# A change to a kernel

A Trainium2 kernel in raw Bass. Each change is traced through the code before it is run; then its result is given, and at the end why.

## The inputs

From the reference program:

~~~python
D_MODEL = 2048
BATCH = 1
SEQ = 512
DEPTH = 1
GLA_HEADS = 4
GLA_KEY_WIDTH = D_MODEL // 2
GLA_VAL_WIDTH = D_MODEL
GLA_DK = GLA_KEY_WIDTH // GLA_HEADS
GLA_DV = GLA_VAL_WIDTH // GLA_HEADS
GLA_GATE_RANK = 16
GLA_GATE_NORMALIZER = 16.0
GLA_CHUNK = 64
CONV_CHANNELS = D_MODEL
CONV_KERNEL = 31
PEER_HEADS = 8
PEER_N_KEYS = 128
PEER_N_EXPERTS = PEER_N_KEYS * PEER_N_KEYS
PEER_DKEY = 256
PEER_HALF = PEER_DKEY // 2
PEER_TOPK = 16
PEER_TOKEN_BLOCK = 128
EPS = 1e-6
IN_SIZES = (GLA_KEY_WIDTH, GLA_KEY_WIDTH, GLA_VAL_WIDTH, GLA_VAL_WIDTH,
            GLA_GATE_RANK, GLA_GATE_RANK, 2 * CONV_CHANNELS, D_MODEL, D_MODEL)
IN_WIDTH = 2 * GLA_KEY_WIDTH + 2 * GLA_VAL_WIDTH + 2 * GLA_GATE_RANK + 2 * CONV_CHANNELS + 2 * D_MODEL
kernel_name = "hybrid_gla_conformer_peer_encoder"
_drawn_inputs = setup_inputs
def setup_inputs(seed: int = 0) -> dict:
    key = jax.random.key(seed)
    ks = jax.random.split(key, 24)
    L, D = DEPTH, D_MODEL
    def nrm(k, shape, scale):
        return jax.random.normal(k, shape, jnp.float32) * scale
    return {
        "x": nrm(ks[0], (BATCH, SEQ, D), 1.0),
        "norm1_g": 1.0 + nrm(ks[1], (L, D), 0.02),
        "w_in": nrm(ks[2], (L, D, IN_WIDTH), D ** -0.5),
        "gla_gk_fwd_w": nrm(ks[3], (L, GLA_GATE_RANK, GLA_KEY_WIDTH), GLA_GATE_RANK ** -0.5),
        "gla_gk_fwd_b": nrm(ks[4], (L, GLA_KEY_WIDTH), 0.1),
        "gla_gk_bwd_w": nrm(ks[5], (L, GLA_GATE_RANK, GLA_KEY_WIDTH), GLA_GATE_RANK ** -0.5),
        "gla_gk_bwd_b": nrm(ks[6], (L, GLA_KEY_WIDTH), 0.1),
        "gla_onorm_g": 1.0 + nrm(ks[7], (L, GLA_HEADS, GLA_DV), 0.02),
        "gla_w_o": nrm(ks[8], (L, GLA_VAL_WIDTH, D), GLA_VAL_WIDTH ** -0.5),
        "conv_w": nrm(ks[9], (L, CONV_KERNEL, CONV_CHANNELS), CONV_KERNEL ** -0.5),
        "conv_b": nrm(ks[10], (L, CONV_CHANNELS), 0.01),
        "conv_ln_g": 1.0 + nrm(ks[11], (L, CONV_CHANNELS), 0.02),
        "conv_ln_b": nrm(ks[12], (L, CONV_CHANNELS), 0.01),
        "conv_w_pw2": nrm(ks[13], (L, CONV_CHANNELS, D), CONV_CHANNELS ** -0.5),
        "w_out": nrm(ks[14], (L, D, D), D ** -0.5),
        "norm2_g": 1.0 + nrm(ks[15], (L, D), 0.02),
        "peer_w_q": nrm(ks[16], (L, D, PEER_HEADS * PEER_DKEY), D ** -0.5),
        "peer_keys": nrm(ks[17], (L, PEER_HEADS, 2, PEER_N_KEYS, PEER_HALF), PEER_HALF ** -0.5),
        "peer_u": nrm(ks[18], (L, PEER_N_EXPERTS, D), D ** -0.5),
        "peer_v": nrm(ks[19], (L, PEER_N_EXPERTS, D), PEER_HEADS ** -0.5),
        "final_norm_g": 1.0 + nrm(ks[20], (D,), 0.02),
    }
def setup_inputs(seed=0):
    import zlib
    import numpy as np
    out = dict(_drawn_inputs(seed))
    spreads = {}
    factors = {'gla_gk_fwd_b': 3.084,
     'gla_gk_bwd_b': 3.06,
     'gla_onorm_g': 46.358,
     'conv_b': 4.042,
     'conv_ln_g': 40.974,
     'conv_ln_b': 80.518,
     'final_norm_g': 23.715,
     'norm2_g': 15.858}
    for name, (base, spread) in spreads.items():
        noise = np.random.default_rng([zlib.crc32(name.encode()), seed]).standard_normal(out[name].shape)
        drawn = base * np.exp(spread * noise) if base else spread * noise
        out[name] = __import__('jax').numpy.asarray(drawn.astype(out[name].dtype))
    for name, factor in factors.items():
        out[name] = (out[name] * factor).astype(out[name].dtype)
    return out
~~~

## The kernel

This version passes the check below. Parts that the changes do not touch are left out, as marked.

~~~python
import concourse.bass as bass
from concourse import mybir
from contextlib import ExitStack
import numpy as np
P = 128
F32 = mybir.dt.float32
U32 = mybir.dt.uint32
I32 = mybir.dt.int32
ALU = mybir.AluOpType
ACT = mybir.ActivationFunctionType
AX = mybir.AxisListType
D = 2048
T = 512
KT = D // P
NB = T // P
# ... lines 16 to 19 left out
RANK = 16
TAPS = 31
PAD = TAPS // 2
EPS = 1e-6
PH = 8
NK = 128
TOP = 16
# ... lines 27 to 30 left out
OV, OOG, OGK = 2048, 4096, 6144
R_N1, R_CB, R_LG, R_LB, R_CW = 0, 1, 2, 3, 4
R_GK = R_CW + TAPS
ROWS = R_GK + 1
# ... lines 35 to 61 left out
UNITS = NB * PH
SIDE = 3 * PH
STEPS = 2 * PH * TOP
US, VS = 2, 4
SLOTS = 4
LAG = 2
# ... lines 68 to 92 left out
class Chain:
    def __init__(self, eng, sem):
        self.eng, self.sem, self.n = eng, sem, 0
    def enter(self):
        self.start = self.n
    def leave(self):
        self.wait()
        self.eng.sem_inc(self.sem, self.start - self.n)
# ... lines 101 to 106 left out
    def step(self, ins):
        self.mark(ins)
        self.wait()
# ... lines 110 to 117 stand in the diff
    with ctx:
        def sb(name, shape, dt=F32):
            return ctx.enter_context(nc.sbuf_tensor(name, shape, dt))
        def sem(name):
            return ctx.enter_context(nc.semaphore(name))
        def view(t, off, *shape):
            n = 1
            for s in shape:
                n *= s
            a = t[:, off:off + n]
            if len(shape) == 2:
                a = a.rearrange("p (a b) -> p a b", b=shape[1])
            elif len(shape) == 3:
                a = a.rearrange("p (a b c) -> p a b c", b=shape[1], c=shape[2])
            return a
        arena_h = sb("arena_h", [P, KT * T])
        arena_o = sb("arena_o", [P, KT * T])
        YB = KT * T
# ... lines 136 to 142 stand in the diff
        ones_d = sb("ones_d", [P, P])
        iota_i = sb("iota_i", [P, TOP], I32)
        iota16 = sb("iota16", [P, TOP])
        cols = sb("cols", [P, KT, ROWS])
        small = sb("small", [P, 64])
        idx_all = sb("idx_all", [P, UNITS + 1, TOP], U32)
        gate_all = sb("gate_all", [P, UNITS, TOP])
        hT = view(arena_h, 0, KT, T)
        h2T = view(arena_h, 0, KT, T)
        oT = view(arena_o, 0, KT, T)
# ... lines 153 to 161 stand in the diff
            for d in shape:
                n *= d
# ... lines 164 to 187 left out
        glow = take(T)
# ... lines 189 to 214 left out
        junk2 = view(arena_h, 0, KT, P)
        qh2 = view(arena_c, SG + 1200, 2, T2)
        junk_h = hT[:, :, 0:P]
        s_2 = view(arena_c, MG, 2, NB2, NK)
        u_row = [view(arena_c, RU + s * D, D) for s in range(US)]
        v_row = [view(arena_c, RV + s * D, D) for s in range(VS)]
        act_u = view(arena_c, SG + 2000, TOP)
        act_g = view(arena_c, SG + 2016, TOP)
        act_w = view(arena_c, SG + 2032, TOP)
        idx_cur = view(arena_c, SG + 2048, 2, TOP).bitcast(U32)
        gbc2 = view(arena_c, MG, D)
        keysT = view(arena_c, MG + 2048, 2 * PH, NK)
        qh0 = view(arena_c, MG, 2, P)
        def topk_work(at, n, **more):
            w, o = {}, at
# ... lines 230 to 246 left out
        assert end <= RU + 5888
        work_1, end = topk_work(SG, 1, cand=view(arena_c, SG + 600, TOP * TOP),
                                cand2=view(arena_c, SG + 856, TOP * TOP),
                                onehot=view(arena_c, SG + 856, 1, TOP, TOP))
        assert end <= SG + 600
        work_2, end = topk_work(SG, NB2, cand=view(arena_c, MG + 512, TOP * TOP),
# ... lines 253 to 290 stand in the diff
        q_mm = sem("q_mm")
        q_ev = sem("q_ev")
# ... lines 293 to 346 left out
        idx_ready = sem("idx_ready")
        u_ready = [sem(f"u_ready{s}") for s in range(US)]
        v_ready = [sem(f"v_ready{s}") for s in range(VS)]
        u_used = sem("u_used")
        v_used = sem("v_used")
        act_done = sem("act_done")
        w_ready = sem("w_ready")
# ... lines 354 to 363 stand in the diff
        fin_sum = sem("fin_sum")
        fin_ms = sem("fin_ms")
        fin_root = sem("fin_root")
        fin_y = sem("fin_y")
        out_done = sem("out_done")
        block = ctx.enter_context(nc.Block())
        x_d = x[0].rearrange("(b p) d -> b p d", p=P)
        out_d = out[0].rearrange("(b p) d -> b p d", p=P)
        def block_of(a, b):
            return a[:, :, bass.ds(b * P, P)]
        def by_tile(a):
            return a.rearrange("p (k j) -> p k j", j=P)
        def slot_all(n):
            return wring[:, (n % RING) * TILE:(n % RING + 1) * TILE]
        def w_tile(n):
            return view(wring, (n % RING) * TILE, KT, P)
        def w_quart(n):
# ... lines 381 to 388 stand in the diff
            def loads(n, i, per, w, at, count):
                for m in range(count):
                    load(n + m, i, per, piece(w, at + m))
            with sp.Fori(0, HEADS) as h:
                loads(0, h, HEAD_TILES, w_in, h * 2 + WQ, 2)
                loads(2, h, HEAD_TILES, w_in, h * 2 + WK, 2)
# ... lines 395 to 431 left out
            for b in range(NB - 1):
                sp.wait_ge(fin_y, b + 1)
                sp.dma_start(by_tile(out_d[b]), block_of(x2, b)).then_inc(out_done, 16)
            for half in range(2):
                part = slice(half * (D // 2), (half + 1) * (D // 2))
                sp.wait_ge(fin_y, NB + half)
                sp.dma_start(out_d[NB - 1][:, part], y_last[:, part]).then_inc(out_done, 16)
            sp.wait_ge(out_done, 16 * (NB + 1))
        @block.gpsimd
        def _(pool):
            G = nc.gpsimd
            G.memset(ident[:], 0.0).then_inc(const_step, 1)
            pool.wait_ge(const_step, 1)
# ... lines 445 to 450 stand in the diff
                            pattern=[[1, P]], channel_multiplier=-1).then_inc(consts, 1)
            G.memset(reset, 1.0).then_inc(const_step, 1)
            pool.wait_ge(const_step, 3)
            G.memset(reset.rearrange("p (c t) -> p c t", t=P)[:, :, 0:1], 0.0).then_inc(consts, 1)
# ... lines 455 to 493 stand in the diff
                for n in range(4):
                    act.wait_ge(q_mm, h * 4 + (n + 1))
                    dst = qT[:, n, :] if n < 2 else kT[:, n - 2, :]
                    A(dst, ps[n][:], ACT.Copy, scale=DK ** -0.5 if n < 2 else 1.0).then_inc(q_ev, 1)
                for u in range(4):
# ... lines 499 to 503 left out
                    A(t_abs, t_abs, ACT.Exp, scale=-1.0).then_inc(z_exp, 1)
# ... lines 505 to 507 left out
                    A(t_e, t_d, ACT.Exp, scale=1.0 / 16 if fwd else -1.0 / 16).then_inc(z_dec, 1)
                    A(dec[:, u, 0:3], dif[:, 0:3], ACT.Exp, scale=1.0 / 16).then_inc(z_dec, 1)
# ... lines 510 to 557 left out
            def ln_out(ln, t, lo, hi):
                A(cv[:, t, lo:hi], cv[:, t, lo:hi], ACT.Silu, bias=cols[:, t, R_LB:R_LB + 1],
                  scale=cols[:, t, R_LG:R_LG + 1]).then_inc(ln["act"], 1)
# ... lines 561 to 600 left out
            def expert(U, k, dotted=u_used, ahead=US):
                one = slice(k, k + 1)
                act.wait_ge(dotted, U * TOP + (k + 1 + ahead))
                A(act_g[:, one], act_u[:, one], ACT.Gelu).then_inc(act_done, 1)
                act.wait_ge(act_done, U * TOP + (k + 1))
                A(act_w[:, one], act_g[:, one], ACT.Copy, scale=gate_all[:, bass.ds(U, 1), k]).then_inc(w_ready, 1)
# ... lines 607 to 631 left out
            def beside(s):
# ... lines 633 to 678 left out
                if s // TOP >= PH - 1 and s % TOP == EXP_AT:
                    first = s // TOP + 1
# ... lines 681 to 706 left out
            for s in range(STEPS):
                expert(s // TOP, s % TOP)
# ... lines 709 to 718 stand in the diff
                    if k == EXP_AT:
                        exponentials(U + 1, 1, work_2)
                    if k == SCORES_AT - 1:
                        queries_out(U + 2, 0, NB2, qh2)
                    if k == SCORES_AT:
                        act.wait_ge(s_free, U + 2)
# ... lines 725 to 728 left out
            def final_sums(blocks):
                for b in blocks:
                    A(sq_f, block_of(x2, b), ACT.Square, accum_out=small[:, 48 + b:49 + b]).then_inc(fin_sum, 1)
                    act.wait_ge(fin_sum, b + 1)
            def final_roots(blocks):
                for b in blocks:
                    act.wait_ge(fin_ms, b + 1)
                    A(small[:, 56 + b:57 + b], small[:, 52 + b:53 + b], ACT.Sqrt).then_inc(fin_root, 1)
            def two_units(i, after):
# ... lines 738 to 750 stand in the diff
                def after(n):
# ... lines 752 to 757 left out
            def gains_load():
                act.wait_ge(mix1_free, PH + 1)
                act.dma_start(gbc_f, final_g.rearrange("(a d) -> a d", a=1).broadcast_to([P, D])).then_inc(gbc_in, 16)
# ... lines 761 to 768 left out
        def _(dve):
            V = nc.vector
            chain = Chain(dve, dve_chain)
            def mean_square(dst, src, n):
                return V.tensor_scalar(small[:, dst:dst + 1], small[:, src:src + 1], 1.0 / n, EPS, ALU.mult, ALU.add)
            def inverse(dst, src):
                return V.reciprocal(small[:, dst:dst + 1], small[:, src:src + 1])
            for p in pair.values():
                dve.sem_inc(p["use"], 2)
            dve.sem_inc(og0["used"], 4)
            dve.sem_inc(og1["used"], 4)
            for o in (out0, out1):
                dve.sem_inc(o["free"], 2)
            dve.sem_inc(out2["free"], 4)
# ... lines 783 to 803 stand in the diff
                chain.enter()
                for u in range(4):
                    d, m = u // 2, u % 2
                    bias = cols[:, bass.ds(h * MT + (8 * d + m), 1), R_GK]
                    dve.wait_ge(z_exp, h * 8 + (2 * u + 1))
                    chain.step(V.tensor_scalar(t_l, ps[4 + u][:], bias, 0.0, ALU.add, ALU.min))
# ... lines 810 to 813 left out
                    src = b3
                    if d:
                        chain.step(V.tensor_tensor(t_l, t_b, t_l, ALU.subtract))
                        src = t_l.rearrange("p (c t) -> p c t", t=P)
# ... lines 818 to 873 left out
            with dve.Fori(0, KT // 4) as i:
                chain.enter()
                for m in range(2):
# ... lines 877 to 882 left out
                    for r in range(TAPS):
                        for t in range(2):
# ... lines 885 to 890 left out
                            else:
                                chain.wait(but=1)
                                ins = V.scalar_tensor_tensor(dst, upad0[:, t, r:r + P], tap, dst, ALU.mult, ALU.add)
# ... lines 894 to 1061 left out
            def conv1(j, first, end):
                for n in range(first, end):
# ... lines 1064 to 1069 left out
                    else:
                        chain.wait(but=1)
                        ins = V.scalar_tensor_tensor(dst, upad1[:, m, r:r + T1], tap, dst, ALU.mult, ALU.add)
# ... lines 1073 to 1112 left out
            def beside(s):
# ... lines 1114 to 1163 left out
                if s in RES2_AT:
                    g = RES2_AT.index(s)
                    if g == 0:
                        dve.wait_ge(x_in[2], 32)
                        dve.wait_ge(x_in[3], 32)
                    for b in range(2):
                        dve.wait_ge(out2["mm"], 2 * g + b + 1)
                        dst = x2[:, 4 * g:4 * g + 4, (2 + b) * P:(3 + b) * P]
                        V.tensor_tensor(dst, by_tile(ps[2 * (g % 2) + b][:]), dst, ALU.add).then_inc(out2["free"], 1)
# ... lines 1173 to 1175 left out
                if NORM2_AT + 2 <= s < NORM2_AT + 4:
                    dve.wait_ge(gbc_in, 64)
# ... lines 1178 to 1184 stand in the diff
                topk = None
                if U >= PH - 1:
                    head = U - (PH - 1)
                    topk = parts_beside(topk_1(head) if head < PH else topk_2(0), 1 if head else FIND_AT)
                for k in range(TOP):
                    s = U * TOP + k
                    if s >= LAG:
                        add_row((s - LAG) // TOP, (s - LAG) // P, (s - LAG) % TOP)
                    dot(U, s // P, k)
                    beside(s)
                    if topk:
# ... lines 1196 to 1224 stand in the diff
                unit(U, 2, parts_beside(topk_2(U - (2 * PH - 1)), 0))
                chain.leave()
            def hand_over(k):
# ... lines 1228 to 1235 stand in the diff
                    mean_square(52 + b, 48 + b, D).then_inc(fin_ms, 1)
            def final_scale(blocks):
                for b in blocks:
                    dve.wait_ge(fin_root, b + 1)
                    chain.step(inverse(60 + b, 56 + b))
                    V.scalar_tensor_tensor(block_of(x2, b), block_of(x2, b), small[:, 60 + b:61 + b],
                                           by_tile(gbc_f), ALU.mult, ALU.mult).then_inc(fin_y, 1)
            def two_units(b, lu, after):
# ... lines 1244 to 1259 stand in the diff
                        ins.then_inc(mix_free, 1)
                        dve.wait_ge(mix_free, lu + (m + 3))
# ... lines 1262 to 1275 left out
            dve.wait_ge(fin_root, NB)
            chain.step(inverse(60 + NB - 1, 56 + NB - 1))
            for half in range(2):
                part = slice(half * (D // 2), (half + 1) * (D // 2))
                V.scalar_tensor_tensor(by_tile(y_last[:, part]),
                                       x2[:, half * (KT // 2):(half + 1) * (KT // 2), (NB - 1) * P:T],
                                       small[:, 60 + NB - 1:60 + NB], by_tile(gbc_f[:, part]),
                                       ALU.mult, ALU.mult).then_inc(fin_y, 1)
        @block.tensor
        def _(pe):
            M = nc.tensor.matmul
            def transposes(banks_first, n_banks, src, done, ready):
                for g in range(n_banks):
                    ready(g)
                    for q in range(4):
                        last = nc.tensor.transpose(ps[(banks_first + g) % 8][:, q * P:q * P + P],
                                                   src(4 * g + q), ident[:])
                    last.then_inc(done, 1)
            def tile_ready(n, i=None, per=0):
                if i is None:
                    pe.wait_ge(w_in_slot[n % RING], 16 * (n // RING + 1))
                else:
# ... lines 1298 to 1313 stand in the diff
                             start=k == 0, stop=k == KT - 1)
                    if k == 0:
                        last.then_inc(w_used, 1)
                return last
            with pe.Fori(0, HEADS) as h:
# ... lines 1319 to 1325 stand in the diff
                    M(ps[4 + u][:], gkw[rank, (u % 2) * P:(u % 2) * P + P], glow[rank, :],
                      start=True, stop=True).then_inc(z_mm, 1)
                pe.wait_ge(q_ev, h * 4 + 4)
                for s in range(4):
                    tile_ready(4 + s, h, HEAD_TILES)
                    for k in range(QUART):
                        kk = s * QUART + k
                        for b in range(NB):
                            last = M(ps[b][:], hT[:, kk, b * P:b * P + P], w_quart(s)[:, k, :],
                                     start=kk == 0, stop=kk == KT - 1)
                            if k == 0 and b == 0:
                                last.then_inc(w_used, 1)
                            if kk == KT - 1:
                                last.then_inc(v_mm, 1)
                pe.wait_ge(z_qk, h * 4 + 4)
                pe.wait_ge(v_ev, h * 4 + 4)
                for u in range(4):
                    for c in range(NB):
                        last = nc.tensor.transpose(ps[u][:, c * P:c * P + P],
# ... lines 1345 to 1353 left out
                def scores(c):
                    if c >= 2:
                        pe.wait_ge(sc_done, h * 4 + (c - 1))
                    for d in range(2):
                        for m in range(MT):
                            last = M(ps[4 + c % 2][:, d * P:d * P + P], km[:, d, m, c * P:c * P + P],
                                     qm[:, d, m, c * P:c * P + P], start=m == 0, stop=m == MT - 1)
                    last.then_inc(sc_mm, 1)
                def heads_out(c):
# ... lines 1363 to 1365 left out
                    for q in range(4):
                        last = nc.tensor.transpose(ps[2 + c % 2][:, q * P:q * P + P],
# ... lines 1368 to 1371 left out
                for c in range(NB):
# ... lines 1373 to 1390 left out
                    for n, (lhs, rhs) in enumerate(terms):
                        last = M(ps[6 + c % 2][:], lhs, rhs, start=n == 0, stop=n == len(terms) - 1)
# ... lines 1393 to 1397 left out
            def two_tiles(first, i, per, act_in, bank, lo, hi):
                for m in range(2):
                    tile_ready(first + m, i, per)
                    last = project(first + m, act_in, bank, lo, hi, m * (hi - lo))
# ... lines 1402 to 1452 left out
                def ready(g):
                    if b * 4 + g >= 8:
                        pe.wait_ge(n2_ev, b * 4 + g - 7)
# ... lines 1456 to 1513 left out
            for t in range(KT):
                last = M(ps[0][:, 0:T1], ones_d[:], cv[:, t, P:T], start=t == 0, stop=t == KT - 1)
# ... lines 1516 to 1549 left out
            def products(i, heads):
                for m in range(2):
                    for k in range(TOP):
# ... lines 1553 to 1564 stand in the diff
                        if 0 <= first < 2 * KT:
                            for step in range(first, first + QUERY_STEP):
                                c, kk = step // KT, step % KT
                                if kk == 0:
                                    tile_ready(SB_WQ2 + 4 + 2 * m + c, i, 4)
                                last = M(ps[c][:, 0:T2], w_tile(2 * m + c)[:, kk, :], h2T2[:, kk, :],
                                         start=kk == 0, stop=kk == KT - 1)
                                if kk == 0:
                                    last.then_inc(w_used, 1)
                                if kk == KT - 1:
                                    last.then_inc(pq_mm, 1)
# ... lines 1576 to 1581 left out
            with pe.Fori(0, (UNITS - SIDE) // 2) as i:
                for n in range(2 * TOP):
                    m, k = n // TOP, n % TOP
# ... lines 1585 to 1598 stand in the diff
def in_quarters(w):
    n = w.shape[1] // 512
    return np.ascontiguousarray(w.reshape(4, QUART, P, n, 512).transpose(3, 0, 2, 1, 4)).reshape(4 * n, P, QUART * 512)
def laid_out(inputs):
    w_in = inputs["w_in"][0]
    out = dict(inputs)
# ... lines 1605 to 1620 stand in the diff
    import concourse.bacc as bacc
# ... lines 1622 to 1625 left out
    inputs = laid_out({name: np.asarray(a) for name, a in inputs.items()})
# ... lines 1627 to 1634 left out
~~~

## The check

Each version is built for the chip and then run in the instruction-level simulator with its race detector on. The run must end, and the outputs must be finite and agree with the reference within bounds. A version can fail by a data race, a semaphore race, a deadlock, NaN or inf, wrong values, a read of memory that it has not written, or a refusal by the build. The simulator fills memory that was never written with NaN and refuses most reads of bytes that still belong to an earlier tile. The race detector takes semaphore waits and drains, with what follows from them, as order. Queue order serves between TensorE's matmuls and transposes, except in the row-tile case below; on another engine it does not order a compute instruction's write after an earlier compute instruction's read, whatever the distance. It also counts as data races, when nothing orders them, two engines on one PSUM bank and 32-partition quadrant, reads included; two matmuls from different row tiles of one tiling mode into one bank and quadrant; and two Pool instructions in which different Q7 cores both read or both write the same 16 partitions, the cores being counted from each operand's start partition. A wait on an engine's compute instruction covers its earlier compute instructions. Most reads of SBUF or PSUM bytes last written under another tensor's name are refused, padding included.

## Change 1, to the kernel above

~~~diff
--- before.py
+++ after.py
@@ -110,8 +110,8 @@
 def hold(eng, sem, value, passed):
     eng.wait_ge(sem, value)
     eng.sem_inc(passed, 1)
-def hybrid_block(nc, x, x_t, col_rows, w_in, w_v, w_gk, gk_f_w, gk_b_w, onorm_g, w_o, w_pw2, w_out, norm2_g, w_q,
-                 keys, u_tab, v_tab, final_g, out):
+def hybrid_block(nc, x, norm1_g, w_in, w_v, w_gk, gk_f_w, gk_f_b, gk_b_w, gk_b_b, onorm_g, w_o, conv_w, conv_b,
+                 ln_g, ln_b, w_pw2, w_out, norm2_g, w_q, keys, uv_tab, final_g, out):
     def piece(w, at):
         return w[bass.ds(at, 1)].rearrange("a p f -> p (a f)")
     ctx = ExitStack()
@@ -136,7 +136,6 @@
         YB = KT * T
         RU, RV, MG = YB, YB + US * D, YB + (US + VS) * D
         SG = MG + 4096
-        RX = RU + SLOTS * D
         arena_c = sb("arena_c", [P, SG + 2080])
         wring = sb("wring", [P, RING * TILE])
         ident = sb("ident", [P, P])
@@ -153,9 +152,10 @@
         x2 = view(arena_o, 0, KT, T)
         cv = view(arena_c, 0, KT, T)
         h2 = view(arena_c, 0, KT, T)
-        sq_x = view(arena_c, 0, KT, T)
-        rstd_x = view(arena_c, SG, T)
-        wgk = view(arena_c, SG + T, KT, 32 + RANK)
+        xb = view(arena_c, 0, NB, D)
+        sq_x = view(arena_c, 8192, D)
+        rows = arena_c[0:ROWS, 10240:10240 + D]
+        wgk = view(arena_c, 12800, KT, 32 + RANK)
         o_ = [0]
         def take(*shape):
             n = 1
@@ -253,38 +253,39 @@
                                 cand2=view(arena_c, MG + 768, TOP * TOP),
                                 onehot=view(arena_c, MG + 1024, NB2, TOP, TOP))
         assert end <= SG + 1200
-        diag1 = view(arena_c, MG + 1536, VS, P)
-        u3_row = [view(arena_h, 0, D), view(arena_h, D, D), view(arena_c, RU, D), view(arena_c, RU + D, D)]
-        u2_row = [view(arena_h, s * D, D) for s in range(SLOTS)]
-        v2_row = [view(arena_c, RU + s * D, D) for s in range(SLOTS)]
-        diag = view(arena_c, RX, SLOTS, P)
-        act_u2 = view(arena_c, RX + 512, 2, TOP)
-        act_g2 = view(arena_c, RX + 544, 2, TOP)
-        act_w2 = view(arena_c, RX + 576, 2, TOP)
+        diag1 = view(arena_c, MG + 1536, SLOTS, P)
+        uv_row = [view(arena_h, 0, 2 * D)] + [view(arena_c, RU + s * 2 * D, 2 * D) for s in range(SLOTS - 1)]
         idx_cur2 = view(arena_c, SG + 1760, 2, TOP).bitcast(U32)
-        gbc_f = view(arena_c, MG, D)
+        diag = view(arena_h, 2 * D, SLOTS, P)
+        act_u2 = view(arena_h, 2 * D + 512, 2, TOP)
+        act_g2 = view(arena_h, 2 * D + 544, 2, TOP)
+        act_w2 = view(arena_h, 2 * D + 576, 2, TOP)
+        gbc_f = view(arena_h, 3 * D, D)
         sq_f = view(arena_c, MG + 2048, KT, P)
         y_last = view(arena_h, 0, D)
         ps = [ctx.enter_context(nc.psum_tensor(f"bank{n}", [P, 512], F32)) for n in range(8)]
         const_step = sem("const_step")
         consts = sem("consts")
         x_in = [sem(f"x_in{b}") for b in range(NB)]
-        cols_in = sem("cols_in")
+        rows_in = sem("rows_in")
+        cols_tr = sem("cols_tr")
+        cols_done = sem("cols_done")
         small_in = sem("small_in")
         gkw_in = sem("gkw_in")
         gbc_in = sem("gbc_in")
         wgk_in = sem("wgk_in")
+        wgk_gap = sem("wgk_gap")
         w_in_slot = [sem(f"w_slot{s}") for s in range(RING)]
         w_used = sem("w_used")
         dve_chain = sem("dve_chain")
         sp_passed = sem("sp_passed")
         pool_passed = sem("pool_passed")
         dve_passed = sem("dve_passed")
-        n1_sq = sem("n1_sq")
         n1_sum = sem("n1_sum")
-        n1_mm = sem("n1_mm")
         n1_ms = sem("n1_ms")
         n1_root = sem("n1_root")
+        n1_xn = sem("n1_xn")
+        n1_tr = sem("n1_tr")
         n1_done = sem("n1_done")
         glow_mm = sem("glow_mm")
         glow_done = sem("glow_done")
@@ -354,10 +355,9 @@
         diag1_ready = sem("diag1_ready")
         mix1_free = sem("mix1_free")
         idx2_ready = sem("idx2_ready")
-        u2_ready = [sem(f"u2_ready{s}") for s in range(SLOTS)]
-        v2_ready = [sem(f"v2_ready{s}") for s in range(SLOTS)]
-        u2_used = sem("u2_used")
-        v2_used = sem("v2_used")
+        uv_ready = [sem(f"uv_ready{s}") for s in range(SLOTS)]
+        dotted2 = sem("dotted2")
+        uv_used = sem("uv_used")
         act2_done = sem("act2_done")
         diag_ready = sem("diag_ready")
         mix_free = sem("mix_free")
@@ -381,8 +381,10 @@
             return view(wring, (n % RING) * TILE, QUART, 512)
         @block.sync
         def _(sp):
-            for c in range(4):
-                sp.dma_start(hT[:, 4 * c:4 * c + 4, :], x_t[:, 4 * c:4 * c + 4, :]).then_inc(x_in[c], 16)
+            for b in range(NB):
+                sp.dma_start(xb[:, b, :], x_d[b]).then_inc(x_in[b], 16)
+            for d in range(2):
+                sp.dma_start(wgk[:, :, 32 * d:32 * d + RANK], w_gk[d]).then_inc(wgk_in, 16)
             def load(n, i, per, src):
                 hold(sp, w_used, i * per + (n + 1), sp_passed)
                 sp.dma_start(slot_all(n), src).then_inc(w_in_slot[n % RING], 16)
@@ -445,6 +447,7 @@
             G.affine_select(out=ident[:], in_=ident[:], compare_op=ALU.not_equal, fill=1.0, base=0,
                             pattern=[[-1, P]], channel_multiplier=1).then_inc(consts, 1)
             G.memset(ones_d[:], 1.0 / D).then_inc(consts, 1)
+            G.memset(wgk[:, :, RANK:32], 0.0).then_inc(wgk_gap, 1)
             G.memset(causal, 1.0).then_inc(const_step, 1)
             pool.wait_ge(const_step, 2)
             G.affine_select(out=causal, in_=causal, compare_op=ALU.is_ge, fill=0.0, base=0,
@@ -455,39 +458,53 @@
             G.iota(iota_i[:], pattern=[[1, TOP]], base=0, channel_multiplier=0).then_inc(const_step, 1)
             pool.wait_ge(const_step, 4)
             G.tensor_copy(iota16[:], iota_i[:]).then_inc(consts, 1)
-            def gathers(turns, idx_sem, idx, u_rows, u_sems, u_free, u_first, v_rows, v_sems, v_free, v_first, first=0):
-                with pool.Fori(0, turns) as i:
+            with pool.Fori(0, PH) as i:
+                for m in range(2):
+                    hold(pool, idx_ready, i * 2 + (m + 1), pool_passed)
+                    for k in range(TOP):
+                        n = m * TOP + k
+                        at = bass.IndirectOffsetOnAxis(ap=idx_cur[:, m, k:k + 1], axis=0)
+                        hold(pool, u_used, i * 2 * TOP + (n + 1), pool_passed)
+                        s = n % US
+                        pool.indirect_dma_start(out=u_row[s], out_offset=None, in_=uv_tab[:, 0:D], in_offset=at)\
+                            .then_inc(u_ready[s], 16)
+                        hold(pool, v_used, i * 2 * TOP + (n + 1), pool_passed)
+                        s = n % VS
+                        pool.indirect_dma_start(out=v_row[s], out_offset=None, in_=uv_tab[:, D:2 * D], in_offset=at)\
+                            .then_inc(v_ready[s], 16)
+            def pair_gathers(idx_sem, idx, idx_first, first):
+                with pool.Fori(0, PH // 2) as i:
                     for m in range(2):
-                        hold(pool, idx_sem, i * 2 + (first + m + 1), pool_passed)
+                        hold(pool, idx_sem, i * 2 + (idx_first + m + 1), pool_passed)
                         for k in range(TOP):
                             n = m * TOP + k
                             at = bass.IndirectOffsetOnAxis(ap=idx[:, m, k:k + 1], axis=0)
-                            hold(pool, u_free, i * 2 * TOP + (u_first + n + 1), pool_passed)
-                            s = n % len(u_rows)
-                            pool.indirect_dma_start(out=u_rows[s], out_offset=None, in_=u_tab[0], in_offset=at)\
-                                .then_inc(u_sems[s], 16)
-                            hold(pool, v_free, i * 2 * TOP + (v_first + n + 1), pool_passed)
-                            s = n % len(v_rows)
-                            pool.indirect_dma_start(out=v_rows[s], out_offset=None, in_=v_tab[0], in_offset=at)\
-                                .then_inc(v_sems[s], 16)
-            gathers(PH, idx_ready, idx_cur, u_row, u_ready, u_used, 0, v_row, v_ready, v_used, 0)
-            gathers(PH // 2, idx_ready, idx_cur, u3_row, u2_ready, u2_used, 0, v_row, v_ready, v_used, STEPS, 2 * PH)
-            gathers(PH // 2, idx2_ready, idx_cur2, u2_row, u2_ready, u2_used, PH * TOP, v2_row, v2_ready, v2_used, 0)
+                            hold(pool, uv_used, i * 2 * TOP + (first + n + 1), pool_passed)
+                            s = n % SLOTS
+                            pool.indirect_dma_start(out=uv_row[s], out_offset=None, in_=uv_tab, in_offset=at)\
+                                .then_inc(uv_ready[s], 16)
+            pair_gathers(idx_ready, idx_cur, 2 * PH, 0)
+            pair_gathers(idx2_ready, idx_cur2, 0, PH * TOP)
         @block.scalar
         def _(act):
             A = nc.scalar.activation
-            act.dma_start(cols[:], col_rows).then_inc(cols_in, 16)
-            act.dma_start(wgk, w_gk).then_inc(wgk_in, 16)
-            for c in range(4):
-                act.wait_ge(x_in[c], 16)
-                A(sq_x[:, 4 * c:4 * c + 2, :], hT[:, 4 * c:4 * c + 2, :], ACT.Square).then_inc(n1_sq, 1)
-            act.wait_ge(n1_ms, 1)
-            A(rstd_x, rstd_x, ACT.Sqrt).then_inc(n1_root, 1)
+            for src, r in ((norm1_g, R_N1), (conv_b, R_CB), (ln_g, R_LG), (ln_b, R_LB)):
+                act.dma_start(rows[r:r + 1, :], src).then_inc(rows_in, 16)
+            act.dma_start(rows[R_CW:R_CW + TAPS, :], conv_w[0]).then_inc(rows_in, 16)
+            act.dma_start(rows[R_GK:R_GK + 1, 0:1024], gk_f_b).then_inc(rows_in, 16)
+            act.dma_start(rows[R_GK:R_GK + 1, 1024:2048], gk_b_b).then_inc(rows_in, 16)
+            for b in range(NB):
+                act.wait_ge(x_in[b], 16)
+                A(sq_x, xb[:, b, :], ACT.Square, accum_out=small[:, b:b + 1]).then_inc(n1_sum, 1)
+                act.wait_ge(n1_sum, b + 1)
+            for b in range(NB):
+                act.wait_ge(n1_ms, b + 1)
+                A(small[:, 8 + b:9 + b], small[:, 4 + b:5 + b], ACT.Sqrt).then_inc(n1_root, 1)
             act.dma_start(gbc_o, onorm_g.rearrange("a h e -> a (h e)").broadcast_to([P, D])).then_inc(gbc_in, 16)
             for d in range(2):
                 rank = slice(32 * d, 32 * d + RANK)
                 act.wait_ge(glow_mm, 1)
-                A(glow[rank, :], ps[6][rank, :], ACT.Copy).then_inc(glow_done, 1)
+                A(glow[rank, :], ps[0][rank, :], ACT.Copy).then_inc(glow_done, 1)
             with act.Fori(0, HEADS) as h:
                 act.dma_start(gkw[0:RANK, :], gk_f_w[0][:, bass.ds(h * DK, DK)]).then_inc(gkw_in, 16)
                 act.dma_start(gkw[32:32 + RANK, :], gk_b_w[0][:, bass.ds(h * DK, DK)]).then_inc(gkw_in, 16)
@@ -709,10 +726,10 @@
                 beside(s)
             def unit_on_diag(U, after):
                 for k in range(TOP):
-                    expert(U, k, u2_used, SLOTS - STEPS)
+                    expert(U, k, dotted2, -STEPS)
                     act.wait_ge(w_ready, U * TOP + (k + 1))
-                    act.wait_ge(v_used, U * TOP + (k + 1))
-                    A(diag1[:, k % VS, :], ident[:], ACT.Copy, scale=act_w[:, k:k + 1]).then_inc(diag1_ready, 1)
+                    act.wait_ge(uv_used, U * TOP + (k + 1 - STEPS))
+                    A(diag1[:, k % SLOTS, :], ident[:], ACT.Copy, scale=act_w[:, k:k + 1]).then_inc(diag1_ready, 1)
                     after(k)
             with act.Fori(2 * PH, 3 * PH - 2) as U:
                 def head_beside(k):
@@ -738,13 +755,13 @@
                 for n in range(2 * TOP):
                     m, k = n // TOP, n % TOP
                     one = slice(k, k + 1)
-                    act.wait_ge(u2_used, i * 2 * TOP + (PH * TOP + n + 1 + SLOTS))
+                    act.wait_ge(dotted2, i * 2 * TOP + (PH * TOP + n + 1))
                     A(act_g2[:, m, one], act_u2[:, m, one], ACT.Gelu).then_inc(act2_done, 1)
                     act.wait_ge(act2_done, i * 4 * TOP + (2 * n + 1))
                     A(act_w2[:, m, one], act_g2[:, m, one], ACT.Copy,
                       scale=gate_all[:, bass.ds(i * 2 + (SIDE + m), 1), k]).then_inc(act2_done, 1)
                     act.wait_ge(act2_done, i * 4 * TOP + (2 * n + 2))
-                    act.wait_ge(v2_used, i * 2 * TOP + (n + 1))
+                    act.wait_ge(uv_used, i * 2 * TOP + (PH * TOP + n + 1))
                     A(diag[:, n % SLOTS, :], ident[:], ACT.Copy, scale=act_w2[:, m, one]).then_inc(diag_ready, 1)
                     after(n)
             def norm_beside(blocks, passed):
@@ -783,21 +800,27 @@
             dve.sem_inc(u_used, US)
             dve.sem_inc(v_used, VS)
             dve.sem_inc(mix_free, 2)
-            for c in range(4):
-                mine = sq_x[:, 4 * c + 2:4 * c + 4, :]
-                dve.wait_ge(x_in[c], 16)
-                chain.step(V.tensor_tensor(mine, hT[:, 4 * c + 2:4 * c + 4, :], hT[:, 4 * c + 2:4 * c + 4, :], ALU.mult))
-                dve.wait_ge(n1_sq, c + 1)
-                V.tensor_tensor(sq_x[:, 4 * c:4 * c + 2, :], sq_x[:, 4 * c:4 * c + 2, :], mine, ALU.add)\
-                    .then_inc(n1_sum, 1)
-            dve.wait_ge(n1_mm, 1)
-            V.tensor_scalar(rstd_x, ps[0][:], EPS, None, ALU.add).then_inc(n1_ms, 1)
-            dve.wait_ge(n1_root, 1)
-            chain.step(V.reciprocal(rstd_x, rstd_x))
-            dve.wait_ge(cols_in, 16)
-            for k in range(KT):
-                V.scalar_tensor_tensor(hT[:, k, :], hT[:, k, :], cols[:, k, R_N1:R_N1 + 1], rstd_x,
-                                       ALU.mult, ALU.mult).then_inc(n1_done, 1)
+            for g in range(2):
+                dve.wait_ge(cols_tr, g + 1)
+                V.tensor_copy(cols[:, 8 * g:8 * g + 8, :],
+                              ps[g][:].rearrange("p (k r) -> p k r", r=64)[:, :, 0:ROWS]).then_inc(cols_done, 1)
+            for b in range(NB):
+                dve.wait_ge(n1_sum, b + 1)
+                mean_square(4 + b, b, D).then_inc(n1_ms, 1)
+            for b in range(NB):
+                dve.wait_ge(n1_root, b + 1)
+                chain.step(inverse(12 + b, 8 + b))
+                V.tensor_scalar(xb[:, b, :], xb[:, b, :], small[:, 12 + b:13 + b], None, ALU.mult)\
+                    .then_inc(n1_xn, 1)
+            dve.wait_ge(cols_done, 2)
+            for b in range(NB):
+                for g in range(4):
+                    n = b * 4 + g
+                    dve.wait_ge(n1_tr, n + 1)
+                    gain = cols[:, 4 * g:4 * g + 4, R_N1:R_N1 + 1].broadcast_to([P, 4, P])
+                    V.tensor_tensor(hT[:, 4 * g:4 * g + 4, b * P:b * P + P],
+                                    ps[n % 8][:].rearrange("p (k t) -> p k t", t=P), gain, ALU.mult)\
+                        .then_inc(n1_done, 1)
             dve.wait_ge(consts, 5)
             dve.wait_ge(gbc_in, 16)
             with dve.Fori(0, HEADS) as h:
@@ -1178,7 +1201,7 @@
                     norm2(s - NORM2_AT, by_tile(gbc2_2))
                 if s == NORM2_AT + 4:
                     dve.wait_ge(n2_h, 4)
-                    dve.sem_inc(u2_used, SLOTS - US)
+                    dve.sem_inc(uv_used, 1)
             chain.step(V.memset(upad1[:, :, PAD + T1:], 0.0))
             V.tensor_copy(idx_cur[:, 0, :], idx_all[:, 0, :]).then_inc(idx_ready, 1)
             for U in range(2 * PH):
@@ -1196,29 +1219,31 @@
                         topk(k)
                     if k == COPY_AT:
                         V.tensor_copy(idx_cur[:, (U + 1) % 2, :], idx_all[:, U + 1, :]).then_inc(idx_ready, 1)
+            dve.wait_ge(u_used, STEPS + US)
+            dve.wait_ge(v_used, STEPS + VS - LAG)
+            dve.sem_inc(uv_used, 2)
             for k in range(TOP - LAG, TOP):
                 add_row(2 * PH - 1, 1, k)
             def unit(U, b, after):
                 for k in range(TOP):
                     s = k % SLOTS
-                    dve.wait_ge(u2_ready[s], (U - 2 * PH) * (16 * TOP // SLOTS) + 16 * (k // SLOTS + 1))
-                    row = by_tile(u3_row[s])
+                    dve.wait_ge(uv_ready[s], (U - 2 * PH) * (16 * TOP // SLOTS) + 16 * (k // SLOTS + 1))
+                    row = by_tile(uv_row[s][:, 0:D])
                     V.scalar_tensor_tensor(row, row, 1.0, block_of(h2, b), ALU.mult, ALU.mult,
-                                           accum_out=act_u[:, k:k + 1]).then_inc(u2_used, 1)
+                                           accum_out=act_u[:, k:k + 1]).then_inc(dotted2, 1)
                     after(k)
                     if k == COPY_AT:
                         nxt = U + 1
                         V.tensor_copy(idx_cur[:, bass.ds(nxt % 2, 1), :], idx_all[:, bass.ds(nxt, 1), :])\
                             .then_inc(idx_ready, 1)
-                dve.wait_ge(v_used, U * TOP + (TOP + VS))
+                dve.wait_ge(uv_used, U * TOP + (TOP + SLOTS - STEPS))
                 for q in range(4):
                     dst = x2[:, 4 * q:4 * q + 4, b * P:b * P + P]
                     ins = V.tensor_tensor(dst, by_tile(ps[4 + q][:]), dst, ALU.add)
                 ins.then_inc(mix1_free, 1)
                 dve.wait_ge(mix1_free, U + (2 - 2 * PH))
-            dve.wait_ge(u_used, STEPS + US)
-            dve.sem_inc(u2_used, US)
             dve.wait_ge(v_used, STEPS + VS)
+            dve.sem_inc(uv_used, 1)
             dve.sem_inc(mix1_free, 1)
             with dve.Fori(2 * PH, 3 * PH - 1) as U:
                 chain.enter()
@@ -1228,8 +1253,6 @@
                 if k == COPY_AT:
                     V.tensor_copy(idx_cur2[:, 0, :], idx_all[:, SIDE, :]).then_inc(idx2_ready, 1)
             unit(SIDE - 1, 2, hand_over)
-            dve.wait_ge(u2_used, PH * TOP + SLOTS)
-            dve.sem_inc(v2_used, SLOTS)
             def final_means(blocks):
                 for b in blocks:
                     dve.wait_ge(fin_sum, b + 1)
@@ -1244,16 +1267,16 @@
                 for n in range(2 * TOP):
                     m, k = n // TOP, n % TOP
                     s = n % SLOTS
-                    dve.wait_ge(u2_ready[s], (lu + PH) * (16 * TOP // SLOTS) + 16 * (n // SLOTS + 1))
-                    row = by_tile(u2_row[s])
+                    dve.wait_ge(uv_ready[s], (lu + PH) * (16 * TOP // SLOTS) + 16 * (n // SLOTS + 1))
+                    row = by_tile(uv_row[s][:, 0:D])
                     V.scalar_tensor_tensor(row, row, 1.0, block_of(h2, b), ALU.mult, ALU.mult,
-                                           accum_out=act_u2[:, m, k:k + 1]).then_inc(u2_used, 1)
+                                           accum_out=act_u2[:, m, k:k + 1]).then_inc(dotted2, 1)
                     if k == TOP // 2:
-                        dve.wait_ge(v2_used, lu * TOP + (m * TOP + SLOTS))
+                        dve.wait_ge(uv_used, lu * TOP + (PH * TOP + m * TOP + SLOTS))
                         V.tensor_copy(idx_cur2[:, 1 - m:2 - m, :], idx_all[:, bass.ds(lu + (SIDE + m + 1), 1), :])\
                             .then_inc(idx2_ready, 1)
                     if k == TOP - 1:
-                        dve.wait_ge(v2_used, lu * TOP + ((m + 1) * TOP + SLOTS))
+                        dve.wait_ge(uv_used, lu * TOP + (PH * TOP + (m + 1) * TOP + SLOTS))
                         for q in range(4):
                             dst = x2[:, 4 * q:4 * q + 4, bass.ds(b * P, P)]
                             ins = V.tensor_tensor(dst, by_tile(ps[4 * m + q][:]), dst, ALU.add)
@@ -1298,16 +1321,26 @@
                     pe.wait_ge(w_in_slot[n % RING], i * (16 // RING * per) + 16 * (n // RING + 1))
             pe.sem_inc(w_used, RING - 1)
             pe.wait_ge(consts, 2)
-            for c in range(4):
-                pe.wait_ge(n1_sum, c + 1)
-                for m in range(2):
-                    last = M(ps[0][:], ones_d[:], sq_x[:, 4 * c + m, :], start=c + m == 0, stop=c == 3 and m == 1)
-            last.then_inc(n1_mm, 1)
-            pe.wait_ge(wgk_in, 16)
+            pe.wait_ge(rows_in, 16 * 7)
+            for g in range(2):
+                for q in range(8):
+                    last = nc.tensor.transpose(ps[g][:, 64 * q:64 * q + ROWS],
+                                               rows[:, (8 * g + q) * P:(8 * g + q + 1) * P], ident[0:ROWS, 0:ROWS])
+                last.then_inc(cols_tr, 1)
+            pe.wait_ge(cols_done, 2)
+            for b in range(NB):
+                pe.wait_ge(n1_xn, b + 1)
+                def ready(g):
+                    if b * 4 + g >= 8:
+                        pe.wait_ge(n1_done, b * 4 + g - 7)
+                transposes(b * 4, 4, lambda t: xb[:, b, t * P:t * P + P], n1_tr, ready)
+            pe.wait_ge(n1_done, 16)
+            pe.wait_ge(wgk_in, 32)
+            pe.wait_ge(wgk_gap, 1)
             for k in range(KT):
-                pe.wait_ge(n1_done, k + 1)
-                last = M(ps[6][0:32 + RANK, :], wgk[:, k, :], hT[:, k, :], start=k == 0, stop=k == KT - 1)
+                last = M(ps[0][0:32 + RANK, :], wgk[:, k, :], hT[:, k, :], start=k == 0, stop=k == KT - 1)
             last.then_inc(glow_mm, 1)
+            pe.wait_ge(glow_done, 2)
             def project(slot, act_in, bank, lo=0, hi=T, at=0):
                 for k in range(KT):
                     last = M(ps[bank][:, at:at + hi - lo], w_tile(slot)[:, k, :], act_in[:, k, lo:hi],
@@ -1319,7 +1352,6 @@
                 for n in range(2 * MT):
                     tile_ready(n, h, HEAD_TILES)
                     project(n, hT, n).then_inc(q_mm, 1)
-                pe.wait_ge(glow_done, 2)
                 pe.wait_ge(gkw_in, h * 32 + 32)
                 for u in range(4):
                     rank = slice(32 * (u // 2), 32 * (u // 2) + RANK)
@@ -1553,12 +1585,11 @@
                         n = m * TOP + k
                         if k == 0:
                             pe.wait_ge(mix1_free, i * 2 + (m + 1))
-                        pe.wait_ge(v_ready[k % VS], (i * 2 + (2 * PH + m)) * (16 * TOP // VS) + 16 * (k // VS + 1))
                         pe.wait_ge(diag1_ready, i * 2 * TOP + (n + 1))
                         for q in range(4):
-                            last = M(ps[4 + q][:], diag1[:, k % VS, :], v_row[k % VS][:, q * 512:q * 512 + 512],
+                            last = M(ps[4 + q][:], diag1[:, k % SLOTS, :], uv_row[k % SLOTS][:, D + q * 512:D + q * 512 + 512],
                                      start=k == 0, stop=k == TOP - 1)
-                        last.then_inc(v_used, 1)
+                        last.then_inc(uv_used, 1)
                         if not heads:
                             continue
                         first = (k - QUERY_FROM) * QUERY_STEP
@@ -1585,14 +1616,14 @@
                     s = n % SLOTS
                     if k == 0:
                         pe.wait_ge(mix_free, i * 2 + (m + 1))
-                    pe.wait_ge(v2_ready[s], i * (32 * TOP // SLOTS) + 16 * (n // SLOTS + 1))
                     pe.wait_ge(diag_ready, i * 2 * TOP + (n + 1))
                     for q in range(4):
-                        last = M(ps[4 * m + q][:], diag[:, s, :], v2_row[s][:, q * 512:q * 512 + 512],
+                        last = M(ps[4 * m + q][:], diag[:, s, :], uv_row[s][:, D + q * 512:D + q * 512 + 512],
                                  start=k == 0, stop=k == TOP - 1)
-                    last.then_inc(v2_used, 1)
-_INS = ["x", "x_t", "col_rows", "w_in", "w_v", "w_gk", "gla_gk_fwd_w", "gla_gk_bwd_w", "gla_onorm_g", "gla_w_o",
-        "conv_w_pw2", "w_out", "norm2_g", "peer_w_q", "peer_keys", "peer_u", "peer_v", "final_norm_g"]
+                    last.then_inc(uv_used, 1)
+_INS = ["x", "norm1_g", "w_in", "w_v", "w_gk", "gla_gk_fwd_w", "gla_gk_fwd_b", "gla_gk_bwd_w", "gla_gk_bwd_b", "gla_onorm_g",
+        "gla_w_o", "conv_w", "conv_b", "conv_ln_g", "conv_ln_b", "conv_w_pw2", "w_out", "norm2_g", "peer_w_q",
+        "peer_keys", "peer_uv", "final_norm_g"]
 def in_tiles(w):
     n = w.shape[1] // P
     return np.ascontiguousarray(w.reshape(KT, P, n, P).transpose(2, 1, 0, 3)).reshape(n, P, KT * P)
@@ -1605,16 +1636,11 @@
     out["w_in"] = in_tiles(np.concatenate([w_in[:, :OV], w_in[:, OOG:OGK], w_in[:, OGK + 2 * RANK:]], axis=1))
     out["w_v"] = in_quarters(w_in[:, OV:OOG])
     out["peer_keys"] = inputs["peer_keys"][0].transpose(3, 0, 1, 2).reshape(P, 2 * PH * NK)
-    gk = w_in[:, OGK:OGK + 2 * RANK].reshape(KT, P, 2, RANK).transpose(1, 0, 2, 3)
-    out["w_gk"] = np.concatenate([gk[:, :, 0], np.zeros_like(gk[:, :, 0]), gk[:, :, 1]], axis=2)
-    out["x_t"] = inputs["x"][0].reshape(T, KT, P).transpose(2, 1, 0)
-    decay_b = np.concatenate([inputs["gla_gk_fwd_b"], inputs["gla_gk_bwd_b"]], axis=1)
-    rows = np.concatenate([inputs["norm1_g"], inputs["conv_b"], inputs["conv_ln_g"], inputs["conv_ln_b"],
-                           inputs["conv_w"][0], decay_b], axis=0)
-    out["col_rows"] = rows.reshape(ROWS, KT, P).transpose(2, 1, 0)
+    out["w_gk"] = w_in[:, OGK:OGK + 2 * RANK].reshape(KT, P, 2, RANK).transpose(2, 1, 0, 3)
     for name in ("gla_w_o", "conv_w_pw2", "peer_w_q"):
         out[name] = in_tiles(inputs[name][0])
     out["w_out"] = in_quarters(inputs["w_out"][0])
+    out["peer_uv"] = np.concatenate([inputs["peer_u"][0], inputs["peer_v"][0]], axis=1)
     return out
 def kernel(**inputs):
     import numpy as np
~~~

### Trace

1. Hunks in order.
- Signature: `x_t`, `col_rows`, `u_tab`, `v_tab` go; `norm1_g`, biases, `conv_w`, `ln_g`, `uv_tab` come.
- `RX` goes. `xb`, `sq_x`, `rows`, `wgk` are placed in `arena_c`.
- Expert rows become `uv_row`, four slots of 2·D. `diag`, `act_*2`, `gbc_f` move to `arena_h`.
- Semaphores: `rows_in`, `cols_tr`, `cols_done`, `wgk_gap`, `n1_xn`, `n1_tr`, `uv_ready`, `dotted2`, `uv_used`.
- SP loads `xb` and `wgk`; Pool fills the `wgk` gap and gathers u/v or uv rows.
- ACT: row loads, squares with accumulator, roots, glow from bank 0, new waits around the diagonals.
- DVE: `cols` copy, first norm, slot releases, dots on `uv_row[s][:, 0:D]`.
- PE: row transposes (banks 0, 1), x transposes (banks 0-7), glow matmul (bank 0), products from the v half without a ready wait.
- Host: `w_gk`, `peer_uv`, `_INS`.

2. Placement. YB = RU = 8192, RV = 12288, MG = 20480, SG = 24576. `xb` is 0-8192, `sq_x` 8192-10240, `rows` 10240-12288, `wgk` 12800-13568: disjoint. `uv_row[0]` is `arena_h` 0-4096; slots 1-3 are `arena_c` 8192-12288, 12288-16384, 16384-20480, ending at MG. `diag` is `arena_h` 4096-4608, `act_*2` 4608-4704, `gbc_f` 6144-8192. `diag1` stays 512 wide. No tensor grows. Where `take` puts `causal`, `reset` and `gbc_o` is left out, so their distance from 8192-13568 cannot be read.

3. Column rows. R_GK is 35 and ROWS is 36. Four single rows, `conv_w[0]` on rows 4-34 and two halves of row 35 make seven DMAs, 112 = `16 * 7`, the full total. Each byte of `rows` is written. Transposes put 36 columns at 64q, q up to 7, ending at 484 of 512, with a 36×36 identity. `cols_tr` 1 and 2 release the copies, which read only `0:ROWS`, so the unwritten PSUM gaps are not read. PE waits `cols_done` 2 before reusing banks 0 and 1. DVE waits `cols_done` 2 before its own reads of `cols`.

4. Statistics. ACT squares block b after `x_in[b]` 16 and waits `n1_sum` b+1 before reusing `sq_x`. DVE turns `small[b]` into 4+b and signals `n1_ms`; ACT writes 8+b; DVE waits `n1_root` and runs `chain.step(inverse(12 + b, 8 + b))`, whose wait covers the following scalar read. The in-place scale of `xb` comes after ACT's read through `n1_root`. The Trainium skill's VectorE page warns that its drain does not make a read-after-write safe; the step's semaphore wait does.

5. Transposes of x. Could a bank be overwritten before its copy? n = 4b+g. n = 0..7 use fresh banks (0 and 1 behind `cols_done`). n = 8 waits `n1_done` 1, the copy of n = 0; n = 15 waits 8, the copy of n = 7. DVE waits `n1_tr` n+1, reads one PSUM operand and one SBUF operand, and writes `hT[:, 4g:4g+4, b*P:...]`. Tile 4g+q of features meets `cols` entry 4g+q on the same partitions, so gain and layout agree. The last count is 16, which PE waits for before the glow matmul.

6. Glow. `w_gk` is now (2, P, KT, 16), matching `wgk[:, :, 32*d:32*d+16]`; both DMAs give 32, and Pool's memset of 16-32 is awaited by `wgk_gap`. All 48 stationary columns are written. The output is bank 0, partitions 0-47; ACT reads partitions 0 and 32 after `glow_mm`, and PE now waits `glow_done` 2 before head 0's first projection takes bank 0. The per-head wait was redundant after that.

7. First gathers. The counts equal the old ones: u waits i·32+n+1 with US initial, v the same with VS. The sources are `uv_tab[:, 0:D]` and `uv_tab[:, D:2 * D]`, row-strided by 4096. Is the index scaled by the table's row rather than by the slice width, and is a nonzero base accepted? No printed line tells how the builder derives it. The destination is [P, D] in both cases. This remains the unresolved reading risk; nothing printed contradicts it.

8. Release of the wide slots. `uv_used` gets 1 after `n2_h` 4, for `arena_h` 0-4096, the same bytes released there before. It gets 2 after `u_used` STEPS+US and `v_used` STEPS+VS-LAG. Slot 1 is both u rows, all dotted. Slot 2 is `v_row[0]` and `v_row[1]`. The two outstanding rows are k = 14 and 15, that is `v_row[2]` and `v_row[3]`, which lie only in slot 3. Is the wait reachable before the tail `add_row` calls? The main loop has added s-LAG up to STEPS-3, so STEPS-LAG additions: yes. Slot 3 follows the wait for STEPS+VS. Only then comes `sem_inc(mix1_free, 1)`, so no PE increment of `uv_used` can stand in for a DVE one in waits 1 to 4.

9. Reuse of a slot. Pool gather N waits `uv_used` N+1; with four initial, product N-4 is done. That product followed `diag1_ready`, ACT's `dotted2` wait and the dot, so both halves are free. Gather 128 of the next phase waits 129, which is product 124, slot 0; the last gather, 255, waits 256, product 251, slot 3. `idx_ready` is 1 plus 16 copies when unit 16 needs 17.

10. Ready counts. Unit 16, k = 0 waits 16; k = 15 waits 64. Unit 20, k = 4 waits 4·64+32 = 288: four gathers per unit per slot for four units, then two. The last phase starts at 8·64+16 = 528; n = 31, lu = 6 gives 14·64+128 = 1024, i.e. 64 gathers per slot. PE dropped `v_ready`: is the v half landed? DVE waited the whole row's `uv_ready`, its dot raised `dotted2`, ACT waited for it and then raised the diagonal semaphore that PE waits on. The chain supplies completion order.

11. ACT counts. `expert(U, k, dotted2, -STEPS)` at U = 16, k = 0 waits 1; `dotted2` starts at 0, so no lead is needed. The `diag1` wait is k+1; k = 4 waits 5, product 0, freeing diagonal slot 0. In the last phase n = 0 waits `dotted2` 129 and `uv_used` 129 = product 124 done. For n = 4 it waits 133, product 128, the first user of `diag[0]`.

12. DVE waits against deadlock. At the end of unit 16, `uv_used` 20 = 4+16; its sixteen dots precede the wait. In the last phase k = 8, m = 0 waits 132, all earlier products; k = 15 waits 148 for products whose dots are already issued. No product depends on a later DVE item.

13. `arena_h` above 4096. `act_u2` and `diag` are first written after unit 23's `uv_used` wait, and `gbc_f` is loaded after `mix1_free` PH+1. That count is 1 plus eight units, so all `products` and their `h2T2` matmuls have ended. `y_last` covers only the u half of slot 0, whose last dot is DVE's own. Later ordering waits around it are unaltered.

14. Weighing. No count is off and no new overlap appears in the printed lines. The riskiest access is slot 2's early release over the v rows, closed by `dve.wait_ge(v_used, STEPS + VS - LAG)` with the tail rows in slot 3. What remains is the column-sliced indirect source and the hidden `take` offsets. A pass is forecast.

Verdict before the run: it passes the check (chance of passing: 77 in 100).

### Result

The version was refused by the build.

~~~text
AssertionError: indirect_dma_start: the indexed AP [[4096, 16384], [1, 2048]] (in_ when in_offset is given, out when out_offset is given) must be contiguous. The chip reads each indexed row at base + index * (product of the sizes after the offset axis) and ignores the AP's strides. Index a contiguous view instead, for example flatten the tensor and multiply the indices by the real row stride.
  line 1658, in kernel: hybrid_block(nc, *args, out)
  line 442, in hybrid_block: @block.gpsimd
  line 469, in _: pool.indirect_dma_start(out=u_row[s], out_offset=None, in_=uv_tab[:, 0:D], in_offset=at)\
~~~

## Trying a fix

The message refuses the indexed view `[[4096, 16384], [1, 2048]]`: 16384 rows of 2048 elements, 4096 apart. It comes from `uv_tab[:, 0:D]`, which the change introduced. The chip multiplies the index by the product of the later sizes, 2048, so index e would reach half of row e/2. Step 7 asked about this and left it open. `uv_tab[:, D:2 * D]` has the same slip, hidden behind the first refusal; the pair gathers take the whole contiguous row. The narrow gathers need contiguous tables. Flattening `uv_tab` would need doubled indices in the first phase and plain ones in the second, though both use `idx_cur`. `laid_out` still copies `peer_u` and `peer_v`, so passing them beside `uv_tab` needs no index change and keeps the paired rows.

~~~diff
--- before.py
+++ after.py
@@ -112,5 +112,5 @@
     eng.sem_inc(passed, 1)
 def hybrid_block(nc, x, norm1_g, w_in, w_v, w_gk, gk_f_w, gk_f_b, gk_b_w, gk_b_b, onorm_g, w_o, conv_w, conv_b,
-                 ln_g, ln_b, w_pw2, w_out, norm2_g, w_q, keys, uv_tab, final_g, out):
+                 ln_g, ln_b, w_pw2, w_out, norm2_g, w_q, keys, u_tab, v_tab, uv_tab, final_g, out):
     def piece(w, at):
         return w[bass.ds(at, 1)].rearrange("a p f -> p (a f)")
@@ -467,9 +467,9 @@
                         hold(pool, u_used, i * 2 * TOP + (n + 1), pool_passed)
                         s = n % US
-                        pool.indirect_dma_start(out=u_row[s], out_offset=None, in_=uv_tab[:, 0:D], in_offset=at)\
+                        pool.indirect_dma_start(out=u_row[s], out_offset=None, in_=u_tab[0], in_offset=at)\
                             .then_inc(u_ready[s], 16)
                         hold(pool, v_used, i * 2 * TOP + (n + 1), pool_passed)
                         s = n % VS
-                        pool.indirect_dma_start(out=v_row[s], out_offset=None, in_=uv_tab[:, D:2 * D], in_offset=at)\
+                        pool.indirect_dma_start(out=v_row[s], out_offset=None, in_=v_tab[0], in_offset=at)\
                             .then_inc(v_ready[s], 16)
             def pair_gathers(idx_sem, idx, idx_first, first):
@@ -1624,5 +1624,5 @@
 _INS = ["x", "norm1_g", "w_in", "w_v", "w_gk", "gla_gk_fwd_w", "gla_gk_fwd_b", "gla_gk_bwd_w", "gla_gk_bwd_b", "gla_onorm_g",
         "gla_w_o", "conv_w", "conv_b", "conv_ln_g", "conv_ln_b", "conv_w_pw2", "w_out", "norm2_g", "peer_w_q",
-        "peer_keys", "peer_uv", "final_norm_g"]
+        "peer_keys", "peer_u", "peer_v", "peer_uv", "final_norm_g"]
 def in_tiles(w):
     n = w.shape[1] // P
~~~

`u_tab[0]` and `v_tab[0]` are contiguous [16384, 2048] views, the sources that the passing version used, so each index is scaled by its true row. `_INS` and the signature gain the two names at the same place. No semaphore or on-chip offset changes; HBM holds the expert rows twice. The build stopped early, so the hidden `take` offsets, the wide slots and the shared `uv_used` count are still unproven. A pass is likelier than not. Chance of passing: 75 in 100.

The patched version passed the check.

The run confirms that the refusal is gone and that the rest of the change, the wide slots and the shared `uv_used` count included, passes the check; the patched version was not run on a chip. The patch cures the fault: indices now meet tables of matching row size, and no order is added. It gives up `uv_tab` as sole expert table, so `peer_u` and `peer_v` return as inputs. The hunks were not tested alone.

## Why change 1 failed

An indirect DMA finds a row at base + index × (the product of the sizes after the offset axis) and ignores the strides of the indexed AP. The rule comes from the build's message. Before the change the gathers indexed `u_tab[0]` and `v_tab[0]`, whole tables in which row stride and row size agree, so the unscaled expert index was right for both.

On a chip. The build refuses this version, so no program exists and nothing reaches a chip.

The trace in hindsight. Step 7 reached the place and let it go. It noted the row stride of the two column slices, asked whether the index is scaled by the table's row or by the slice width, and then left the question open as "nothing printed contradicts it". Step 14 listed it as a remaining risk and still forecast a pass.

The kernel before the change gave no evidence for a sliced source. The mismatch between stride and row size was computable from `peer_uv` and `D`. The counts of steps 8 to 12 recompute correctly, and the patched version keeps those waits.

To carry over. The AP that an indirect DMA indexes, the source when `in_offset` is given or the destination when `out_offset` is given, must be contiguous. For a column slice, compare the row stride with the product of the sizes after the offset axis; if they differ, index a contiguous table instead, or rescale the index over a contiguous view.
